# A change to a kernel

A Trainium2 kernel in raw Bass. Each change is traced through the code before it is run; then its result is given, and at the end why.

## The inputs

From the reference program:

~~~python
D_MODEL = 2048
BATCH = 1
SEQ = 256
DEPTH = 2
MIX_WIDTH = 2048
CONV_WIDTH = 1024
CONV_KERNEL = 31
MOBA_HEADS = 8
MOBA_HEAD_DIM = 128
MOBA_WIDTH = MOBA_HEADS * MOBA_HEAD_DIM
MOBA_BLOCK = 256
MOBA_TOPK = 3
MOBA_QCHUNK = 32
EVEN_IN = 3 * CONV_WIDTH + 4 * MOBA_WIDTH
DSA_HEADS = 16
DSA_HEAD_DIM = 128
DSA_WIDTH = DSA_HEADS * DSA_HEAD_DIM
Q_LORA = 512
KV_LORA = 256
IDX_HEADS = 16
IDX_DIM = 64
DSA_TOPK_MAX = 256
DSA_QCHUNK = 128
ODD_IN = Q_LORA + KV_LORA + IDX_DIM + IDX_HEADS + DSA_WIDTH
N_EVEN = (DEPTH + 1) // 2
N_ODD = DEPTH // 2
EPS = 1e-6
CHUNK = 64
N_MIXERS = 3
DA_HEAD_DIM = 128
DA_HEADS = D_MODEL // (2 * DA_HEAD_DIM)
DA_VALUE_DIM = 2 * DA_HEAD_DIM
Q_BLOCK = 128
S5_GROUP = 16
S5_GROUPS = D_MODEL // S5_GROUP
S5_STATE = 64
S5_DT_MIN = 0.001
S5_DT_MAX = 0.1
RET_QK_DIM = 256
RET_HEADS = D_MODEL // RET_QK_DIM
RET_V_DIM = 2 * RET_QK_DIM
ROPE_BASE = 10000.0
D_FF = 4 * D_MODEL
N_A = (DEPTH + N_MIXERS - 1) // N_MIXERS
N_C = DEPTH // N_MIXERS
def setup_inputs(seed=0):
    out = dict(first_inputs(seed))
    for name, value in second_inputs(seed + 1).items():
        if name != "x":
            out[name + "_2"] = value
    return out
def setup_inputs(seed=0):
    import zlib
    import numpy as np
    out = dict(_drawn_inputs(seed))
    spreads = {}
    factors = {'even_norm': 6.215,
     'even_b_glu': 7.424,
     'even_b_dw': 4.061,
     'even_conv_ln_g': 6.694,
     'even_conv_ln_b': 7.648,
     'even_b_pw': 4.753,
     'odd_norm': 3.673,
     'odd_q_norm': 5.036,
     'odd_kv_norm': 8.0,
     'odd_ik_ln_g': 5.045,
     'odd_ik_ln_b': 5.931,
     'norm_mlp_2': 2.677,
     'norm_final_2': 7.773,
     'a_subln_2': 3.842,
     'b_a_re_2': 64.0,
     'b_a_im_2': 35.128,
     'b_log_dt_2': 40.256,
     'b_b_re_2': 49.576,
     'b_b_im_2': 49.48,
     'b_c_re_2': 50.024,
     'b_c_im_2': 48.88}
    for name, (base, spread) in spreads.items():
        noise = np.random.default_rng([zlib.crc32(name.encode()), seed]).standard_normal(out[name].shape)
        drawn = base * np.exp(spread * noise) if base else spread * noise
        out[name] = jnp.asarray(drawn.astype(out[name].dtype))
    for name, factor in factors.items():
        out[name] = (out[name] * factor).astype(out[name].dtype)
    return out
~~~

## The kernel

This version passes the check below. Parts that the changes do not touch are left out, as marked.

~~~python
from contextlib import ExitStack
import itertools
import math
import numpy as np
import concourse.bass as bass
from concourse import mybir
ALU = mybir.AluOpType
ACT = mybir.ActivationFunctionType
AX = mybir.AxisListType
F32 = mybir.dt.float32
F32R = mybir.dt.float32r
I32 = mybir.dt.int32
# ... lines 13 to 15 left out
RS = 4
# ... lines 17 to 27 left out
NCOLS = _n
# ... lines 29 to 34 left out
    def up(self, key, by=1):
        self.n += by
        self.at[key] = self.n
        return self.sem, by
# ... lines 39 to 46 left out
def build_program(nc, t):
    top = ExitStack()
    signals = []
    def sb(name, shape, dt=F32, ctx=top):
        return ctx.enter_context(nc.sbuf_tensor(name, shape, dt))
    def sig(name):
        signals.append(Signal(top.enter_context(nc.semaphore(f"s_{name}"))))
        return signals[-1]
    RAW = sb("RAW", [128, NR, 2048])
    ctx = ExitStack()
# ... lines 57 to 64 stand in the diff
    WL = sb("WL", [128, RS, 1024], F32R, ctx)
    ctx.close()
    ctx = ExitStack()
    sb("pad_rd", [128, RS * 1024 - 1280], ctx=ctx)
    RD = [sb("RD2", [128, 2, 4, 160], ctx=ctx)]
    ctx.close()
    sb("places_wl", [128, RS, 1024])
    X = sb("X", [128, 2, D])
    sb("pad_a1", [128, 112])
    ctx = ExitStack()
    A1h = sb("A1h", [128, 16, 256], F32R, ctx)
    A1l = sb("A1l", [128, 16, 256], F32R, ctx)
    ctx.close()
    HT = sb("HT", [128, 16, 256])
    US = sb("US", [128, 64, 64])
    GU = US[:, :, :].rearrange("p (a b) c -> p a (b c)", b=4)
    CV = sb("CV", [128, 640])
    CID = sb("CID", [128, 256])
    ST = sb("ST", [128, 64])
    NS = sb("NS", [128, 64])
    DG = sb("DG", [128, 256])
    RB = sb("RB", [128, 256])
    G = [top.enter_context(nc.psum_tensor(f"G{i}", [128, 512], F32)) for i in range(4)]
    TB = [top.enter_context(nc.psum_tensor(f"T{i}", [128, 512], F32)) for i in range(4)]
    PARITY = CV[:, NCOLS:NCOLS + 2]
# ... lines 90 to 94 left out
    ctx = ExitStack()
# ... lines 96 to 115 left out
    ctx = ExitStack()
# ... lines 117 to 131 left out
    CQ, IK, IKT, IQ = zv(0, 2, 512), zv(1024, 2, 128), zv(1280, 256), zv(1536, 8, 256)
# ... lines 133 to 136 left out
    ctx = ExitStack()
# ... lines 138 to 155 left out
    TC = sb("TC", [128, 64, 64], ctx=ctxs)
    TS = sb("TS", [128, 64, 64], ctx=ctxs)
    LAM = sb("LAM", [128, 2, 8, 64], ctx=ctxs)
# ... lines 159 to 163 left out
    TCF, TSF = (t.rearrange("p a b -> p (a b)") for t in (TC[:, :, :], TS[:, :, :]))
    BR = [TCF[:, 1024 * i:1024 * i + 1024] for i in range(2)]
# ... lines 166 to 172 left out
    CDQ = [VAR5[:, 512 * i:512 * i + 512].rearrange("p (a b) -> p a b", b=128) for i in range(2)]
# ... lines 174 to 178 left out
    MAG = M4[:, :]
# ... lines 180 to 185 stand in the diff
        B = [(sb(f"Bh{i}0", [128, 8, 256], F32R, ctx), sb(f"Bl{i}0", [128, 8, 256], F32R, ctx))]
        RE = [sb(f"RE{i}{j}", [128, 512], ctx=ctx) for j in range(2)]
        SQ = [sb(f"SQ{i}{j}", [128, 512], ctx=ctx) for j in range(2)]
        B.append((sb(f"Bh{i}1", [128, 8, 256], F32R, ctx), sb(f"Bl{i}1", [128, 8, 256], F32R, ctx)))
        return [b[0] for b in B], [b[1] for b in B], RE, SQ
    ctx = ExitStack()
    MLP = [mlp_memory(0, ctx)]
    ctx.close()
# ... lines 194 to 204 stand in the diff
    A3h = sb("A3h", [128, 16, 256], F32R, ctx)
# ... lines 206 to 212 left out
    def col(name, i=0, n=1):
        return CV[:, COLS[name] + i:COLS[name] + i + n]
    def pairs(ap):
        return ap.rearrange("p (a b) -> p a b", b=256)
    chunks, SHAPE, first_chunk, STEPS, G_of = [], {}, {}, {}, {}
    turn = itertools.cycle((0, 2))
# ... lines 219 to 221 left out
        first_chunk[tag], STEPS[tag] = len(chunks), steps
# ... lines 223 to 228 left out
        first_chunk[tag] = len(chunks)
# ... lines 230 to 266 left out
    def mlp_weights(l):
        w1, w2 = t["mlp_w1_2"][l], t["mlp_w2_2"][l]
        for s in range(9):
# ... lines 270 to 272 left out
            if s > 0:
# ... lines 274 to 279 stand in the diff
    mlp_weights(1)
    halves = [(c, h) for c, ch in enumerate(chunks) if ch[2] for h in range(2)]
    half_of = {ch: n for n, ch in enumerate(halves)}
    def first_half(tag):
        return half_of[first_chunk[tag], 0]
    def last_half(tag):
        return first_half(tag) + SHAPE[tag][0] // 2 - 1
# ... lines 287 to 300 left out
    c_mk, c_kg, c_io, c_par = sig("c_mk"), sig("c_kg"), sig("c_io"), sig("c_par")
    raw_b, raw_c = [sig(f"raw_b{i}") for i in range(2)], [sig(f"raw_c{i}") for i in range(2)]
# ... lines 303 to 305 left out
    n_h = sig("n_h")
# ... lines 307 to 332 left out
    p_gen = sig("p_gen")
    sp_w, sp_r = sig("sp_w"), sig("sp_r")
    c_t, c_c = sig("c_t"), sig("c_c")
# ... lines 336 to 344 stand in the diff
    wt_t, wt_c = sig("wt_t"), sig("wt_c")
    f_mm, f_c = sig("f_mm"), sig("f_c")
# ... lines 347 to 349 left out
    scan = sig("scan")
    x_rot = sig("x_rot")
    x_sum = sig("x_sum")
    fd_mm = sig("fd_mm")
    y_mm = sig("y_mm")
    y_sum = sig("y_sum")
    gelu = sig("gelu")
    g_hi = sig("g_hi")
    g_low = sig("g_low")
# ... lines 359 to 361 left out
    def by_phase(b, m, j):
# ... lines 363 to 368 stand in the diff
        return (x_up if tag[:2] == "gg" else ev_d)[tag, 1]
    def head_out(h):
        return raw_read[first_chunk[f"uv{h // 8}"]] if h % 8 == 7 else o_t["o", h]
    def taken(tag, i):
        if tag == "s5_y":
            return y_sum[14 + i]
        if tag == "s5_w":
            return wt_c[15]
        return ev_a[tag, i] if (tag, i) in ev_a.at else ev_d[tag, i]
    FIRST = (("sq", 0), None, ("sq", 1), ("turn", 4), ("turn", 5), ("turn", 6), ("turn", 7), ("sq", 2), ("sq", 3),
             ("scale", 0), ("rows", 0))
    HEADS_E = [s for h in range(9) for s in ((("scores", h),) if h < 8 else ()) +
               ((("turn", h - 1), ("pv", h - 1)) if h else ())]
# ... lines 382 to 392 stand in the diff
        def step(n):
            for _ in range(n):
                next(side[0], None)
        def beside(steps):
            side[0] = itertools.chain(side[0], steps)
        def finish():
            for _ in side[0]:
                pass
        def mm(out, lhsT, rhs, start, stop):
            return e.matmul(out, lhsT, rhs, start=start, stop=stop, skip_group_check=True)
        def gemm(tag, Ah, Al, ready=None, soon=None):
            kts, N, fm, order = SHAPE[tag]
            B, pair = G_of[tag], G.index(G_of[tag][0]) // 2
            for i in range(2):
                if pair in on_pair:
                    e.wait_ge(*taken(on_pair[pair], i))
            on_pair[pair] = tag
            seen = 0
            for h in range(kts // 2):
                n = next(half)
                e.wait_ge(*w_lo[n])
                for j in range(2):
                    kt = order[h // 2] + 2 * (h % 2) + j
# ... lines 416 to 429 left out
                    else:
                        for i in range(2):
                            o = B[i][:, 0:N]
                            tk = slice(128 * i, 128 * i + 128)
# ... lines 434 to 451 left out
        def norm_block(ph, blk, tag):
            yield
            for p in (2 * blk, 2 * blk + 1):
                e.wait_ge(*x_ready(tag))
                norm_turn(ph, p)
                yield
# ... lines 458 to 468 left out
        for blk in range(2):
# ... lines 470 to 696 left out
        def outputs_a(i):
# ... lines 698 to 703 left out
            for h in hs:
# ... lines 705 to 713 left out
                mm(T[:, 256:512], pT[:, 256:384], v1, False, True).then_inc(*pv_mm.up(("a", h)))
# ... lines 715 to 725 left out
        for i in range(4):
# ... lines 727 to 730 left out
            gemm(f"av{i}", A1h, A1l)
            finish()
            beside(outputs_a(i))
        def ao_ready(kt):
            if kt % 2 == 0:
                e.wait_ge(*o_l["a", kt // 2])
        for i in range(4):
# ... lines 738 to 744 stand in the diff
                    for i in range(2):
                        gemm(f"m{l}u{s}{i}", Ah, Al, None if s or i else a_ready(f"m{l}"))
                if s > 0:
                    o = (s - 1) % 2
                    for i in range(4):
                        gemm(f"m{l}d{s - 1}{i}", Bh[o], Bl[o],
# ... lines 751 to 756 stand in the diff
                if n in C_STEPS:
                    q = C_STEPS.index(n)
                    e.wait_ge(*p_gen["cd", q])
                    if q:
                        e.wait_ge(*c_c[q - 1])
                    for i in range(2):
                        for c in range(4):
# ... lines 764 to 771 stand in the diff
                e.wait_ge(*wt_c[a - 1])
            else:
                for i in range(2):
                    e.wait_ge(*taken(on_pair[1], i))
            for i in range(2):
                for m in range(4):
# ... lines 778 to 786 stand in the diff
            tk.then_inc(*f_mm.up(a))
        def drive(a):
            T = TB[a % 2]
            e.wait_ge(*wt_c[a])
            e.wait_ge(*u_sc[a])
            if a >= 2:
                e.wait_ge(*b_rot[a - 2])
            for i in range(2):
                for m in range(4):
                    tk = mm(T[:, 256 * i + 64 * m:256 * i + 64 * m + 64], WT[a % 2][:, i, m, :], US[:, 4 * a + m, :],
                            True, True)
# ... lines 798 to 804 stand in the diff
        def readout(a):
# ... lines 806 to 831 stand in the diff
        mlp(1, A3h, A3l, None)
    def act(e):
        half, split, limit, side = itertools.count(), [0], [BEFORE_OO], [iter(())]
        def step(n):
            for _ in range(n):
                next(side[0], None)
        def beside(steps):
            side[0] = itertools.chain(side[0], steps)
# ... lines 840 to 842 left out
        def fn(out, in_, func, scale=1.0, bias=0.0):
            return e.activation(out, in_, func, scale=scale, bias=bias)
        def copy(out, in_, scale=1.0):
            return e.activation(out, in_, ACT.Copy, scale=scale, bias=0.0)
        def summed(out, in_, func, total, bias=0.0):
            return e.activation(out, in_, func, scale=1.0, bias=bias, accum_out=total)
        def split_next():
            n = split[0]
            split[0] += 1
            c, h = halves[n]
            N = chunks[c][1][1]
            if h == 0:
                e.wait_ge(*w_in[c % NR][c])
            if n >= RS:
                e.wait_ge(*w_read[n - RS])
            copy(WH[:, n % RS, 0:2 * N], RAW[:, c % NR, h * 2 * N:(h + 1) * 2 * N]).then_inc(*w_hi.up(n))
        def gemm(tag, soon=None):
            for h in range(SHAPE[tag][0] // 2):
                n = next(half)
                while split[0] < min(n + RS, limit[0], len(halves)):
                    split_next()
                if soon is not None and h == 1:
                    soon()
                step(STEPS[tag])
        def norm_high(ph, p, Ah, gains):
            T = pairs(TB[2 + p % 2][:, :])
            e.wait_ge(*n_t[ph, p])
            if ph == "s":
# ... lines 871 to 873 left out
                a.then_inc(*n_h.up((ph, p)))
                return
            copy(Ah[:, 2 * p, :], T[:, 0, :], gains(2 * p))
            copy(Ah[:, 2 * p + 1, :], T[:, 1, :], gains(2 * p + 1)).then_inc(*n_h.up((ph, p)))
        def squares(ph, blk, *ready):
            for w in ready:
                e.wait_ge(*w)
            for i in range(2):
                if blk:
# ... lines 883 to 891 stand in the diff
                    yield
        def root(tmp, m, key):
            e.wait_ge(*d_step[key, "mean"])
            fn(tmp, m, ACT.Sqrt).then_inc(*a_step.up((key, "root")))
        def exps(p, st, key):
# ... lines 897 to 905 left out
        def take_fm(tag, dst, c0):
            for i in range(2):
                e.wait_ge(*whole_bank(tag, i))
                copy(dst[:, c0 + 2 * i:c0 + 2 * i + 2, :], pairs(G_of[tag][i][:, :])).then_inc(*ev_a.up((tag, i)))
        def take_tm(tag, dst, n0, ready):
            for i in range(2):
# ... lines 912 to 914 left out
                copy(dst[:, i, n0:n0 + 512], G_of[tag][i][:, :], RC[i]).then_inc(*ev_a.up((tag, i)))
# ... lines 916 to 926 left out
        for blk in range(2):
# ... lines 928 to 1098 left out
        limit[0] = BEFORE_UV
# ... lines 1100 to 1168 left out
        def mlp_gain(l):
            return lambda k: col("norm_mlp", 16 * l + k)
        for i in range(4):
            gemm(f"ao{i}")
# ... lines 1173 to 1179 stand in the diff
                    for nb in range(2):
                        tag = f"m{l}u{s}{nb}"
                        gemm(tag)
                        for i in range(2):
                            k = 4 * nb + 2 * i
                            e.wait_ge(*whole_bank(tag, i))
                            if s or nb:
                                e.wait_ge(*(ev_d[f"m{l}u{s}0", i] if nb else ev_d[f"m{l}u{s - 1}1", i]))
                            fn(pairs(RE[i][:, :]), pairs(G_of[tag][i][:, :]), ACT.Relu).then_inc(*m_relu.up((tag, i)))
                            e.wait_ge(*ev_d[tag, i])
                            if s >= 2:
                                e.wait_ge(*w_read[last_half(f"m{l}d{s - 2}3")])
                            copy(Bh[s % 2][:, k:k + 2, :], pairs(SQ[i][:, :])).then_inc(*m_h.up((l, s, k // 2)))
                if s > 0:
# ... lines 1194 to 1205 stand in the diff
                if n - 8 in C_STEPS:
                    q = C_STEPS.index(n - 8)
                    e.wait_ge(*c_t[q])
                    if q:
                        e.wait_ge(*p_gen["r", 4 * q - 1])
                    for i in range(2):
                        T = TB[2 + i][:, :].rearrange("p (a b) -> p a b", b=32)
                        copy(CTM[i], T)
                        copy(CTD[i][0:64], T[0:64, :, 0:16])
                        a = copy(CTD[i][64:128], T[64:128, :, 16:32])
                    a.then_inc(*c_c.up(q))
                if n in T_STEPS:
                    yield from tables(T_STEPS.index(n))
                yield
        def tables(q):
            k, v = TS[:, 16 * q:16 * q + 16, :], TC[:, 16 * q:16 * q + 16, :]
            e.wait_ge(*t_arg[q, 0])
            e.activation(k, v, ACT.Copy, scale=1.0, bias=MAGIC).then_inc(*t_tab.up((q, 0)))
            e.wait_ge(*t_tab[q, 0])
            e.activation(k, k, ACT.Copy, scale=1.0, bias=-MAGIC).then_inc(*t_tab.up((q, 1)))
# ... lines 1226 to 1232 left out
                e.wait_ge(*d_step["hpi"])
# ... lines 1234 to 1241 stand in the diff
                e.wait_ge(*b_mm[a - 2])
            for i in range(2):
                c = copy(WT[a % 2][:, i, :, :], G[2 + i][:, :].rearrange("p (a b) -> p a b", b=128))
            c.then_inc(*wt_c.up(a))
        def within(a):
            e.wait_ge(*f_mm[a])
            if a >= 2:
# ... lines 1249 to 1261 stand in the diff
                o = GU[32 * m:32 * m + 32, 4 * q:4 * q + 4, :].rearrange("p a (k j) -> p a j k", j=4)[:, :, j, :]
                g = fn(o, YS[q % 2][32 * j:32 * j + 32, :, m, :], ACT.Gelu_apprx_tanh)
            g.then_inc(*gelu.up((q, m)))
# ... lines 1265 to 1285 stand in the diff
        e.wait_ge(*gelu[3, 3])
        e.dma_start(GR2[:, :], t["final2_row"]).then_inc(*c_row2.up("c", 16))
        for b in range(4):
            gemm(f"gl{b}")
            for i in range(2):
                e.wait_ge(*whole_bank(f"gl{b}", i))
                if b:
                    e.wait_ge(*x_up[f"gg{b - 1}", i])
                copy(VL[i][:, :], G_of[f"gl{b}"][i][:, :]).then_inc(*ev_a.up((f"gl{b}", i)))
# ... lines 1295 to 1303 left out
        for k, i in ((0, 0), (0, 1), (1, 0), (2, 0)):
            xs = X[:, i, 512 * k:512 * k + 512]
            e.wait_ge(*gain[k, i])
            copy(xs, xs, RC[i]).then_inc(*fin_a.up((k, i)))
    def dve(e):
        half, split, limit, side = itertools.count(), [0], [BEFORE_OO], [iter(())]
# ... lines 1310 to 1312 left out
        def beside(steps):
            side[0] = itertools.chain(side[0], steps)
# ... lines 1315 to 1317 left out
        def tt(out, a, b, op):
            return e.tensor_tensor(out, a, b, op)
# ... lines 1320 to 1328 left out
        def split_next():
            n = split[0]
            split[0] += 1
            c, h = halves[n]
            N = chunks[c][1][1]
            hi = WH[:, n % RS, 0:2 * N].bitcast(F32)
            e.wait_ge(*w_hi[n])
            tt(WL[:, n % RS, 0:2 * N], RAW[:, c % NR, h * 2 * N:(h + 1) * 2 * N], hi, ALU.subtract).then_inc(*w_lo.up(n))
        def gemm(tag, soon=None):
            for h in range(SHAPE[tag][0] // 2):
                n = next(half)
                while split[0] < min(n + RS, limit[0], len(halves)):
                    split_next()
                if soon is not None and h == 1:
                    soon()
                step(STEPS[tag])
# ... lines 1345 to 1351 left out
        def norm_block(ph, blk, Ah, Al, gains):
            yield
            for p in (2 * blk, 2 * blk + 1):
                if Al is not None:
                    norm_low(ph, p, Ah, Al, gains)
                yield
# ... lines 1358 to 1396 left out
        def accumulate(tag, n0, scale=None):
# ... lines 1398 to 1408 left out
        for blk in range(2):
# ... lines 1410 to 1644 left out
        limit[0] = BEFORE_UV
# ... lines 1646 to 1743 left out
        def mlp(l, ph, Ah, Al, gains, after=None):
            Bh, Bl, RE, SQ = MLP[l]
            for s in range(9):
                if s < 8:
                    for nb in range(2):
                        tag = f"m{l}u{s}{nb}"
                        gemm(tag)
                        for i in range(2):
                            k, R, S = 4 * nb + 2 * i, pairs(RE[i][:, :]), pairs(SQ[i][:, :])
                            e.wait_ge(*m_relu[tag, i])
                            if s or nb:
                                e.wait_ge(*m_l[(l, s, i) if nb else (l, s - 1, 2 + i)])
                            stt(S, pairs(G_of[tag][i][:, :]), 0.0, R, ALU.max, ALU.mult).then_inc(*ev_d.up((tag, i)))
                            e.wait_ge(*m_h[l, s, k // 2])
                            low(Bl[s % 2][:, k:k + 2, :], S, Bh[s % 2][:, k:k + 2, :]).then_inc(*m_l.up((l, s, k // 2)))
                if s > 0:
                    for i in range(4):
                        gemm(f"m{l}d{s - 1}{i}")
                        accumulate(f"m{l}d{s - 1}{i}", 512 * i, R2)
                        if s == 8:
                            beside(norm_block(ph, i, Ah, Al, gains) if after is None else after(i))
            finish()
            norm_scale(ph, 3)
        def exp_parts(z, out1, outm1):
            zc, k, kk, rr, p = aw[2:7]
            then(ts(zc, z, -87.3, 88.0, ALU.max, ALU.min))
            then(ts(k, zc, 1.4426950408889634, MAGIC, ALU.mult, ALU.add))
# ... lines 1771 to 1781 stand in the diff
            then(e.tensor_copy(kk, WI.bitcast(F32)))
            then(tt(p, p, kk, ALU.mult))
            if outm1 is not None:
# ... lines 1785 to 1788 left out
        def s5_params():
            LR, LI = col("a_re", 0, 64), col("a_im", 0, 64)
            dt, th, zr, em = aw[0], aw[1], aw[7], aw[8]
            yield from exp_parts(col("log_dt", 0, 64), dt, None)
            then(tt(zr, LR, dt, ALU.mult))
            yield from exp_parts(zr, MAG, em)
            then(tt(th, LI, dt, ALU.mult))
# ... lines 1796 to 1801 stand in the diff
            then(ts(f, f, 3.14159, -3.14159, ALU.min, ALU.max))
# ... lines 1803 to 1807 left out
            then(tt(t1, s2, s2, ALU.mult))
# ... lines 1809 to 1818 stand in the diff
            then(tt(cre, cre, den, ALU.mult))
            yield
            then(tt(cim, ni, LR, ALU.mult))
# ... lines 1822 to 1827 stand in the diff
            for i, (p, q, op) in enumerate(((B0, B1, ALU.subtract), (B1, B0, ALU.add))):
                for h in range(2):
# ... lines 1830 to 1836 stand in the diff
            e.memset(pw[0][0], 1.0)
# ... lines 1838 to 1843 stand in the diff
                then(tt(pw[n][0], pw[n][0], t1, ALU.subtract))
# ... lines 1845 to 1851 stand in the diff
            then(tt(M4[:, :], M4[:, :], M4[:, :], ALU.mult), "m4")
            then(ts(FQ, FQ, 4.0, None, ALU.mult), "fq4")
            yield
            for m in range(4):
                for j in range(4):
# ... lines 1857 to 1891 stand in the diff
            tt(W[:, 0, :], W[:, 0, :], Zz[:, 1, :], ALU.add).then_inc(*b_sum.up(a))
            e.wait_ge(*b_sum[a])
            e.wait_ge(*mg[a])
            for i in range(2):
# ... lines 1896 to 1903 stand in the diff
            q = a // 4
            e.wait_ge(*y_mm[a])
# ... lines 1906 to 1908 left out
            tt(YS[q % 2][:, a % 4, :, :], G[a % 2][:, 0:256].rearrange("p (a b) -> p a b", b=64), DU[a % 2],
               ALU.add).then_inc(*y_sum.up(a))
        def low_tiles(q):
            k = slice(4 * q, 4 * q + 4)
            e.wait_ge(*g_hi[q])
            tt(A1l[:, k, :], GU[:, k, :], A1h[:, k, :].bitcast(F32), ALU.subtract).then_inc(*g_low.up(q))
# ... lines 1915 to 1921 left out
        for a in range(18):
            if a >= 2:
                output(a - 2)
            if a < 16:
# ... lines 1926 to 1934 stand in the diff
            gemm(f"gl{b}")
# ... lines 1936 to 1944 left out
        def gains(k):
# ... lines 1946 to 1963 left out
    def pool(e):
# ... lines 1965 to 1976 left out
        for i in range(2):
            e.dma_start(BR[i], t["s5_b"][i]).then_inc(*raw_b[i].up("c", 16))
        def tt(out, a, b, op):
            return e.tensor_tensor(out, a, b, op)
        def products(x, y, at, m0):
# ... lines 1982 to 1987 left out
            tt(TP[3], y, lam[0], ALU.mult).then_inc(*p_gen.up("p"))
            e.wait_ge(*p_gen["p"])
        def sums(out, ops):
            for g in range(2):
                ps, cs = slice(64 * g, 64 * g + 64), slice(16 * g, 16 * g + 16)
                for i in range(2):
# ... lines 1994 to 1999 stand in the diff
        e.memset(KEEP[:, 0:1], 0.0).then_inc(*zeros.up("keep"))
        e.wait_ge(*d_step["lam5"])
        for a in range(16):
            m = slice(4 * a, 4 * a + 4)
            if a:
                e.wait_ge(*p_gen["w", a - 1])
# ... lines 2006 to 2008 left out
            sums(STW, (ALU.subtract, ALU.add)).then_inc(*p_gen.up(("w", a)))
            e.wait_ge(*p_gen["w", a])
            e.dma_start(SPW[a], STW).then_inc(*sp_w.up(a, 16))
            if a == 0:
# ... lines 2013 to 2029 stand in the diff
                e.wait_ge(*c_c[q])
                if q < 3:
                    masked(q + 1)
            if a:
                e.wait_ge(*p_gen["r", a - 1])
            else:
                e.wait_ge(*p_gen["w", 15])
# ... lines 2037 to 2041 left out
            sums(STR[:, :, :, 32:160], (ALU.add, ALU.subtract)).then_inc(*p_gen.up(("r", a)))
            e.wait_ge(*p_gen["r", a])
            e.dma_start(SPR[a], STR).then_inc(*sp_r.up(a, 16))
# ... lines 2045 to 2051 left out
        for q in range(4):
            m = slice(16 * q, 16 * q + 16)
            e.wait_ge(*t_tab[q, 1])
            tt(TS[:, m, :], TC[:, m, :], TS[:, m, :], ALU.subtract).then_inc(*t_arg.up((q, 1)))
        e.wait_ge(*w_read[last_half("m0d63")])
        e.wait_ge(*m_l[0, 7, 3])
        for i in range(2):
# ... lines 2059 to 2065 stand in the diff
                e.wait_ge(*y_sum[a - 2])
            tt(DU[a % 2], US[:, m, :], DST[:, m].unsqueeze(2).to_broadcast([128, 4, 64]), ALU.mult).then_inc(*du.up(a))
            if a >= 2:
                e.wait_ge(*scan[a - 2])
# ... lines 2070 to 2073 left out
        for a in range(16):
# ... lines 2075 to 2083 stand in the diff
        def load(c):
# ... lines 2085 to 2093 left out
        def matrices(a):
            if a < 2:
                e.wait_ge(*w_read[last_half("m0d63")])
                e.wait_ge(*m_l[0, 7, 3])
            else:
# ... lines 2099 to 2116 stand in the diff
        for k in (3, 0, 1, 2):
# ... lines 2118 to 2128 left out
    def _(eng):
        sp(eng)
    @block.gpsimd
    def _(eng):
        pool(eng)
    @block.scalar
    def _(eng):
        act(eng)
    @block.vector
    def _(eng):
        dve(eng)
    @block.tensor
    def _(eng):
# ... lines 2142 to 2195 left out
~~~

## The check

Each version is built for the chip and then run in the instruction-level simulator with its race detector on. The run must end, and the outputs must be finite and agree with the reference within bounds. A version can fail by a data race, a semaphore race, a deadlock, NaN or inf, wrong values, a read of memory that it has not written, or a refusal by the build. The simulator fills memory that was never written with NaN and refuses most reads of bytes that still belong to an earlier tile.

## Change 1, to the kernel above

~~~diff
--- before.py
+++ after.py
@@ -57,8 +57,8 @@
     WH = sb("WH", [128, RS, 1024], F32R, ctx)
     ctx.close()
     ctx = ExitStack()
-    WT = [sb(f"WT{i}", [128, 2, 4, 128], ctx=ctx) for i in range(2)]
-    WW = [sb(f"WW{i}", [128, 2, 256], ctx=ctx) for i in range(2)]
+    sb("pad_wt", [128, (RS - 1) * 1024], ctx=ctx)
+    WT = [sb("WT1", [128, 2, 4, 128], ctx=ctx)]
     ctx.close()
     sb("places_wh", [128, RS, 1024])
     ctx = ExitStack()
@@ -180,6 +180,7 @@
     FQ = ST[:, :]
     iota = CV[:, COLS["w_dw"]:COLS["w_dw"] + 64]
     HPI = NS[:, 20:21]
+    WT = [LAM[:, :, :, :].rearrange("p a b c -> p (a b c)").rearrange("p (a b c) -> p a b c", a=2, b=4)] + WT
     SPW = nc.dram_tensor("s5_w", (16, 128, 2, 4, 128), F32, kind="Internal").ap()
     SPR = nc.dram_tensor("s5_r", (16, 128, 2, 4, 160), F32, kind="Internal").ap()
     def mlp_memory(i, ctx):
@@ -194,11 +195,9 @@
     ctx = ExitStack()
     WB = [sb(f"WB{i}", [128, 2, 4, 128], ctx=ctx) for i in range(2)]
     FD = [sb(f"FD{i}", [128, 4, 128], ctx=ctx) for i in range(2)]
-    sb("pad_wb", [128, 512], ctx=ctx)
-    RD = [sb(f"RD{i}", [128, 2, 4, 160], ctx=ctx) for i in range(2)] + RD
+    RD = [sb(f"RD{i}", [128, 2, 4, 160], ctx=ctx) for i in range(2)] + RD + [sb("RD3", [128, 2, 4, 160], ctx=ctx)]
     ZZ = [sb(f"ZZ{i}", [128, 2, 256], ctx=ctx) for i in range(2)]
     XX = [sb(f"XX{i}", [128, 2, 2, 256], ctx=ctx) for i in range(2)]
-    XS = [sb(f"XS{i}", [128, 2, 4, 64], ctx=ctx) for i in range(2)]
     ctx.close()
     ctxs.close()
     ctx = ExitStack()
@@ -274,6 +273,7 @@
                 for i in range(4):
                     weights(f"m{l}d{s - 1}{i}", w2[1024 * (s - 1):1024 * s], 1024, 512 * i, steps=1)
     mlp_weights(0)
+    next(turn)
     for i in range(4):
         weights(f"gl{i}", t["b_w_glu_2"][0], 2048, 512 * i, steps=1)
         weights(f"gg{i}", t["b_w_glu_2"][0], 2048, 2048 + 512 * i, steps=1)
@@ -336,9 +336,8 @@
     t_arg = sig("t_arg")
     t_tab = sig("t_tab")
     w_back = [sig(f"w_back{i}") for i in range(2)]
-    r_back = [sig(f"r_back{i}") for i in range(3)]
-    stack = sig("stack")
-    stack3 = sig("stack3")
+    r_back = [sig(f"r_back{i}") for i in range(4)]
+    stack = [sig(f"stack{i}") for i in range(4)]
     u_sc = sig("u_sc")
     du = sig("du")
     mg = sig("mg")
@@ -363,6 +362,8 @@
         return HT[32 * m:32 * m + 32, 4 * b:4 * b + 4, 64 * j:64 * j + 64]
     def stacked(b, m, j):
         return US[32 * j:32 * j + 32, 16 * b + m:16 * b + 16:4, :]
+    def block_bank(a):
+        return G[a] if a < 2 else TB[2 + a % 2]
     def whole_bank(tag, i):
         return w_read[last_half(tag)] if i else bank0[tag]
     def x_ready(tag):
@@ -382,11 +383,11 @@
     LN_E = (("mean", 0), ("center", 0), ("center", 4), ("var", 0), ("out", 0), ("split", 0), ("out", 4), ("split", 4))
     PREP_O = ("cq", "ckv", "turn_cq", "ik", "turn_ckv", "turn_ik")
     TOP_O = [(s, i) for i in range(2) for s in (0, 2, 4, 6, "marks")] + [("mask", 0), ("mask", 1)]
-    C_STEPS = (92, 115, 138, 161)
-    T_STEPS = (200, 201, 202, 203)
+    C_STEPS = (96, 132, 156, 180)
+    T_STEPS = (219, 220, 221, 222)
     HEADS_O = [[(k, r - k) for k in (4, 3, 2, 1, 0) if 0 <= r - k < 16] for r in range(20)]
-    RESCALE = (("dots", 0), None, ("x", 0), None, ("sq", 0), ("x", 1), ("sq", 1), ("x", 2), ("sq", 2), ("x", 3),
-               ("sq", 3), ("exps", 0), ("scale", 0), None, ("rows", 0))
+    RESCALE = (("x", 0), ("sq", 0), ("x", 1), ("sq", 1), ("x", 2), ("sq", 2), ("x", 3), ("sq", 3), ("dots", 0), None,
+               ("exps", 0), ("scale", 0), None, ("rows", 0))
     BEFORE_OO, BEFORE_UV, BEFORE_GL = first_half("oo0"), first_half("oo0") + 6, first_half("gl0")
     def pe(e):
         half, side, on_pair = itertools.count(), [iter(())], {}
@@ -738,7 +739,7 @@
             gemm(f"ao{i}", A2ha, A2la, None if i else ao_ready)
             beside(norm_block("m0", i, f"ao{i}"))
         finish()
-        def mlp(l, Ah, Al, ph):
+        def mlp(l, Ah, Al, ph, last=None):
             Bh, Bl = MLP[l][0:2]
             for s in range(9):
                 if s < 8:
@@ -751,6 +752,8 @@
                              None if i else (lambda kt, s=s: kt % 2 or e.wait_ge(*m_l[l, s - 1, kt // 2])))
                         if s == 8 and ph is not None:
                             beside(norm_block(ph, i, f"m{l}d7{i}"))
+            if last is not None:
+                last()
             finish()
         def turn_c():
             for n in range(C_STEPS[3] + 1):
@@ -764,8 +767,6 @@
                             m = e.transpose(TB[2 + i][:, 128 * c:128 * c + 128], CDQ[i][:, c, :], IDENT)
                     m.then_inc(*c_t.up(q))
                 yield
-        beside(turn_c())
-        mlp(0, A1h, A1l, "s")
         def turn_w(a):
             e.wait_ge(*w_back[a % 2][a])
             if a:
@@ -778,9 +779,13 @@
                     tk = e.transpose(G[2 + i][:, 128 * m:128 * m + 128], WB[a % 2][:, i, m, :], IDENT)
             tk.then_inc(*wt_t.up(a))
         def within(a):
-            T, W, R = TB[2 + a % 2], WB[a % 2], RD[a % 3]
-            e.wait_ge(*r_back[a % 3][a])
-            e.wait_ge(*(f_c[a - 2] if a >= 2 else n_h["s", 6 + a]))
+            T, W, R = block_bank(a), WB[a % 2], RD[a % 4]
+            e.wait_ge(*w_back[a % 2][a])
+            e.wait_ge(*r_back[a % 4][a])
+            if a < 2:
+                e.wait_ge(*taken(on_pair[0], a))
+            else:
+                e.wait_ge(*(n_h["s", 4 + a] if a < 4 else f_c[a - 2]))
             for m in range(4):
                 for i in range(2):
                     tk = mm(T[0:32, 128 * m:128 * m + 128], W[:, i, m, 96:128], R[:, i, m, 0:128], i == 0, i == 1)
@@ -798,7 +803,8 @@
             tk.then_inc(*b_mm.up(a))
         def feed(a):
             e.wait_ge(*f_c[a])
-            e.wait_ge(*(y_sum[a - 2] if a >= 2 else taken(on_pair[0], a)))
+            if a >= 2:
+                e.wait_ge(*y_sum[a - 2])
             for m in range(4):
                 tk = mm(G[a % 2][:, 64 * m:64 * m + 64], FD[a % 2][:, m, :], US[:, 4 * a + m, :], m == 0, False)
             tk.then_inc(*fd_mm.up(a))
@@ -806,26 +812,30 @@
             e.wait_ge(*x_sum[a])
             for m in range(4):
                 for i in range(2):
-                    tk = mm(G[a % 2][:, 64 * m + 1:64 * m + 64], RD[a % 3][:, i, m, 32:160], XS[a % 2][:, i, m, 0:63],
+                    tk = mm(G[a % 2][:, 64 * m + 1:64 * m + 64], RD[a % 4][:, i, m, 32:160], ZZ[a % 2][:, i, 64 * m:64 * m + 63],
                             False, i == 1)
             tk.then_inc(*y_mm.up(a))
+        def first_blocks():
+            within(0)
+            within(1)
+        beside(turn_c())
+        mlp(0, A1h, A1l, "s", first_blocks)
         turn_w(0)
-        within(0)
         rows("s", TB[1])
-        for a in range(17):
-            if a < 16:
-                drive(a)
-            if a < 15:
+        turn_w(1)
+        for a in range(16):
+            drive(a)
+            if 1 <= a < 15:
                 turn_w(a + 1)
-            if a < 16:
-                feed(a)
-            if a < 15:
+            feed(a)
+            if 1 <= a < 15:
                 within(a + 1)
             if a:
                 readout(a - 1)
         on_pair[0], on_pair[1] = "s5_y", "s5_w"
         for i in range(4):
-            gemm(f"gl{i}", A1h, A1l, None if i else (lambda kt: kt % 4 or e.wait_ge(*g_low[kt // 4])))
+            gemm(f"gl{i}", A1h, A1l, None if i else (lambda kt: kt % 4 or e.wait_ge(*g_low[kt // 4])),
+                 None if i else (lambda: readout(15)))
             gemm(f"gg{i}", A1h, A1l)
             beside(norm_block("m1", i, f"gg{i}"))
         finish()
@@ -883,9 +893,11 @@
                     e.wait_ge(*n_sq[ph, blk - 1, i])
                 summed(TB[i][:, 0:512], X[:, i, 512 * blk:512 * blk + 512], ACT.Square,
                        NS[:, 4 * i + blk:4 * i + blk + 1]).then_inc(*n_sq.up((ph, blk, i)))
-        def norm_block(ph, blk, tag, Ah, gains):
+        def norm_block(ph, blk, tag, Ah, gains, between=None):
             squares(ph, blk, x_ready(tag))
             yield
+            if between is not None:
+                between()
             if Ah is not None:
                 for p in (2 * blk, 2 * blk + 1):
                     norm_high(ph, p, Ah, gains)
@@ -1173,7 +1185,7 @@
             beside(norm_block("m0", i, f"ao{i}", A1h, mlp_gain(0)))
         finish()
         root(NS[:, 10:12], NS[:, 8:10], "m0")
-        def mlp(l, ph, Ah, gains):
+        def mlp(l, ph, Ah, gains, last=None):
             Bh, Bl, RE, SQ = MLP[l]
             for s in range(9):
                 if s < 8:
@@ -1194,12 +1206,13 @@
                     for i in range(4):
                         gemm(f"m{l}d{s - 1}{i}")
                         if s == 8:
-                            beside(norm_block(ph, i, f"m{l}d7{i}", Ah, gains))
+                            beside(norm_block(ph, i, f"m{l}d7{i}", Ah, gains, last if i == 3 else None))
             finish()
-            root(NS[:, 10:12], NS[:, 8:10], ph)
+            if last is None:
+                root(NS[:, 10:12], NS[:, 8:10], ph)
         def params():
             for n in range(T_STEPS[3] + 1):
-                if n == 10:
+                if n == 22:
                     e.wait_ge(*d_step["fq"])
                     fn(aw[4], aw[3], ACT.Sin)
                     fn(aw[5], aw[3], ACT.Sin, 0.5).then_inc(*a_step.up("sin"))
@@ -1234,8 +1247,6 @@
             fn(k, k, ACT.Sin, 2 * math.pi * (1 - 2e-7))
             yield
             fn(v, v, ACT.Sin, -2 * math.pi, HPI).then_inc(*t_tab.up((q, 3)))
-        beside(params())
-        mlp(0, "s", HT, lambda k: col("norm_mix", 16 + k))
         def turned(a):
             e.wait_ge(*wt_t[a])
             if a >= 2:
@@ -1249,13 +1260,10 @@
                 e.wait_ge(*fd_mm[a - 2])
             elif a == 0:
                 e.wait_ge(*zeros["fd"])
+            T = block_bank(a)[0:32, :].rearrange("p (a b) -> p a b", b=128)
             for j in range(4):
-                c = copy(FD[a % 2][32 * j:32 * j + 32, :, 32 * j:128],
-                         TB[2 + a % 2][0:32, :].rearrange("p (a b) -> p a b", b=128)[:, :, 0:128 - 32 * j])
+                c = copy(FD[a % 2][32 * j:32 * j + 32, :, 32 * j:128], T[:, :, 0:128 - 32 * j])
             c.then_inc(*f_c.up(a))
-        def stack_last(m, j):
-            e.wait_ge(*n_h["s", 7])
-            copy(stacked(3, m, j), by_phase(3, m, j)).then_inc(*stack3.up((m, j)))
         def gelus(q, m):
             e.wait_ge(*y_sum[4 * q + 3])
             for j in range(4):
@@ -1265,21 +1273,27 @@
             if m == 3:
                 e.wait_ge(*gelu[q, 3])
                 copy(A1h[:, 4 * q:4 * q + 4, :], GU[:, 4 * q:4 * q + 4, :]).then_inc(*g_hi.up(q))
-        turned(0)
-        within(0)
+        def first_matrices():
+            root(NS[:, 10:12], NS[:, 8:10], "s")
+            turned(0)
+            within(0)
+        beside(params())
+        mlp(0, "s", HT, lambda k: col("norm_mix", 16 + k), first_matrices)
+        turned(1)
+        within(1)
         for a in range(17):
-            if a < 15:
+            if 1 <= a < 15:
                 turned(a + 1)
                 within(a + 1)
-            if a < 8:
-                stack_last(a // 2, 2 * (a % 2))
-                stack_last(a // 2, 2 * (a % 2) + 1)
+            if a == 12:
+                limit[0] = first_half("gl0") + 2
+                for _ in range(2):
+                    split_next()
             if a >= 5:
                 gelus((a - 5) // 4, (a - 5) % 4)
         limit[0] = len(halves)
         e.wait_ge(*fd_mm[15])
-        e.wait_ge(*scan[15])
-        for _ in range(RS):
+        for _ in range(RS - 2):
             split_next()
         for m in range(4):
             gelus(3, m)
@@ -1771,11 +1785,12 @@
             then(ts(k, k, -MAGIC, None, ALU.add))
             then(stt(rr, k, -0.693145751953125, zc, ALU.mult, ALU.add))
             then(stt(rr, k, -1.4286068203094172e-06, rr, ALU.mult, ALU.add))
+            yield
             then(ts(p, rr, 1.0 / 40320, 1.0 / 5040, ALU.mult, ALU.add))
             for f in (720, 120, 24, 6, 2, 1):
                 then(tt(p, p, rr, ALU.mult))
                 then(ts(p, p, 1.0 / f, None, ALU.add))
-                if f == 24:
+                if f in (120, 6, 1):
                     yield
             then(tt(p, p, rr, ALU.mult))
             then(ts(WI, k, 127.0, 8388608.0, ALU.add, ALU.mult))
@@ -1796,6 +1811,7 @@
             k, f = aw[2], aw[3]
             then(ts(k, th, 1.0 / (2 * math.pi), MAGIC, ALU.mult, ALU.add))
             then(ts(k, k, -MAGIC, None, ALU.add))
+            yield
             then(stt(f, k, -6.28125, th, ALU.mult, ALU.add))
             then(stt(f, k, -0.0019350051879882812, f, ALU.mult, ALU.add))
             then(stt(f, k, -3.019916050561733e-07, f, ALU.mult, ALU.add))
@@ -1809,10 +1825,12 @@
             then(tt(t1, t1, MAG, ALU.mult))
             then(stt(nr, t1, -2.0, em, ALU.mult, ALU.add))
             then(tt(ni, MAG, s1, ALU.mult))
+            yield
             then(tt(den, LR, LR, ALU.mult))
             then(tt(t1, LI, LI, ALU.mult))
             then(tt(den, den, t1, ALU.add))
             then(e.reciprocal(den, den))
+            yield
             then(tt(cre, nr, LR, ALU.mult))
             then(tt(t1, ni, LI, ALU.mult))
             then(tt(cre, cre, t1, ALU.add))
@@ -1822,6 +1840,7 @@
             then(tt(t1, nr, LI, ALU.mult))
             then(tt(cim, cim, t1, ALU.subtract))
             then(tt(cim, cim, den, ALU.mult))
+            yield
             e.wait_ge(*raw_b[0]["c"])
             e.wait_ge(*raw_b[1]["c"])
             B0, B1 = (b.rearrange("p (a b) -> p a b", b=16) for b in BR)
@@ -1830,7 +1849,9 @@
                     hs = slice(32 * h, 32 * h + 32)
                     cr, ci = (v[:, hs].unsqueeze(2).to_broadcast([128, 32, 16]) for v in (cre, cim))
                     tt(T1, p[:, hs, :], cr, ALU.mult)
+                    yield
                     then(tt(T2, q[:, hs, :], ci, ALU.mult))
+                    yield
                     then(tt(BB[i][:, hs, :], T1, T2, op), "bb")
                     yield
             pw = [(LAM[:, 0, n, :], LAM[:, 1, n, :]) for n in (3, 4, 5, 6, 7)]
@@ -1838,6 +1859,7 @@
             e.memset(pw[0][1], 0.0)
             then(ts(pw[1][0], nr, 1.0, None, ALU.add))
             then(e.tensor_copy(pw[1][1], ni))
+            yield
             for n, (x, y) in ((2, (1, 1)), (3, (2, 1)), (4, (2, 2))):
                 then(tt(t1, pw[x][1], pw[y][1], ALU.mult))
                 then(tt(pw[n][0], pw[x][0], pw[y][0], ALU.mult))
@@ -1845,7 +1867,7 @@
                 then(tt(t1, pw[x][0], pw[y][1], ALU.mult))
                 then(tt(pw[n][1], pw[x][1], pw[y][0], ALU.mult))
                 then(tt(pw[n][1], pw[n][1], t1, ALU.add))
-            yield
+                yield
             for n in range(3):
                 e.tensor_copy(LAM[:, :, n, :], LAM[:, :, 6 - n, :]).then_inc(*d_step.up("lam5"))
             then(tt(M4[:, :], M4[:, :], M4[:, :], ALU.mult))
@@ -1857,35 +1879,23 @@
                     e.tensor_copy(DST[32 * j:32 * j + 32, m:64:4], col("b_d", 0, 16)[32 * m:32 * m + 32, :]).then_inc(
                         *d_step.up("dst"))
                     yield
-        def every_other():
-            for _ in s5_params():
-                yield
-                yield
-        beside(every_other())
-        def stacks(b):
-            yield
-            yield
-            if b == 3:
-                return
-            for h in range(2):
-                e.wait_ge(*n_h["s", 2 * b + 1])
-                for m in (2 * h, 2 * h + 1):
-                    for j in range(4):
-                        c = e.tensor_copy(stacked(b, m, j), by_phase(b, m, j))
-                c.then_inc(*stack.up(b))
-                yield
+        def params():
+            for _ in range(6):
+                yield
+            yield from s5_params()
+        beside(params())
         e.memset(HPI, math.pi / 2).then_inc(*d_step.up("hpi"))
-        mlp(0, "s", None, None, None, stacks)
+        mlp(0, "s", None, None, None, lambda b: ())
         def rot(v, a):
             return v[:, 4 * a:4 * a + 4, :].rearrange("p a b -> p (a b)").unsqueeze(1).to_broadcast([128, 2, 256])
         def chain(a):
-            n, B, W, Zz = a % 2, pairs(TB[a % 2][:, :]), WW[a % 2], ZZ[a % 2]
+            n, B, W, Zz = a % 2, pairs(TB[a % 2][:, :]), XX[a % 2][:, 0, :, :], ZZ[a % 2]
             e.wait_ge(*b_mm[a])
             if a >= 2:
-                e.wait_ge(*scan[a - 2])
-            tt(W[:, :, :], B, rot(TC, a), ALU.mult)
+                e.wait_ge(*x_sum[a - 2])
+            tt(W, B, rot(TC, a), ALU.mult)
             if a >= 2:
-                e.wait_ge(*x_rot[a - 2])
+                e.wait_ge(*y_mm[a - 2])
             tt(Zz[:, :, :], B, rot(TS, a), ALU.mult).then_inc(*b_rot.up(a))
             e.wait_ge(*b_rot[a])
             tt(W[:, 1, :], W[:, 1, :], Zz[:, 0, :], ALU.subtract)
@@ -1896,8 +1906,6 @@
                 d = e.tensor_tensor_scan(Zz[:, i, :], MG[n], W[:, i, :], 0.0, ALU.mult, ALU.add)
             d.then_inc(*scan.up(a))
             e.wait_ge(*scan[a])
-            if a >= 2:
-                e.wait_ge(*x_sum[a - 2])
             tt(XX[n][:, 0, :, :], Zz[:, :, :], rot(TC, a), ALU.mult)
             tt(XX[n][:, 1, :, :], Zz[:, :, :], rot(TS, a), ALU.mult).then_inc(*x_rot.up(a))
         def output(a):
@@ -1926,9 +1934,12 @@
                 chain(a)
             if a in (9, 13, 17):
                 low_tiles((a - 9) // 4)
+            if a in (14, 15):
+                limit[0] = first_half("gl0") + 2
+                split_next()
             if a == 16:
                 limit[0] = len(halves)
-                for _ in range(RS):
+                for _ in range(RS - 2):
                     split_next()
         low_tiles(3)
         for b in range(4):
@@ -1994,6 +2005,14 @@
                     d = tt(out[ps, i, :, :].rearrange("p a (b c) -> p a b c", c=32)[:, :, :, cs],
                            TP[2 * i][ps], TP[2 * i + 1][ps], ops[i])
             return d
+        def masked(q):
+            for i in range(2):
+                e.wait_ge(*raw_c[i]["c"])
+                v = BR[i].rearrange("p (a b) -> p a b", b=64)[:, 4 * q:4 * q + 4, :]
+                for g in range(2):
+                    d = e.tensor_scalar(CDQ[i][:, :, 64 * g:64 * g + 64], v, PARITY[:, g:g + 1], 1.0 - 2 * i,
+                                        ALU.mult, ALU.mult)
+            d.then_inc(*p_gen.up(("cd", q)))
         e.memset(STW, 0.0).then_inc(*zeros.up("st"))
         e.memset(KEEP[:, :], 1.0).then_inc(*zeros.up("st"))
         e.wait_ge(*zeros["st"])
@@ -2013,17 +2032,10 @@
                 for i in range(2):
                     e.dma_start(BR[i], t["s5_c"][i]).then_inc(*raw_c[i].up("c", 16))
                 e.memset(STR, 0.0).then_inc(*zeros.up("str"))
-        e.wait_ge(*c_par["c"])
+            if a == 4:
+                e.wait_ge(*c_par["c"])
+                masked(0)
         e.wait_ge(*zeros["str"])
-        def masked(q):
-            for i in range(2):
-                e.wait_ge(*raw_c[i]["c"])
-                v = BR[i].rearrange("p (a b) -> p a b", b=64)[:, 4 * q:4 * q + 4, :]
-                for g in range(2):
-                    d = e.tensor_scalar(CDQ[i][:, :, 64 * g:64 * g + 64], v, PARITY[:, g:g + 1], 1.0 - 2 * i,
-                                        ALU.mult, ALU.mult)
-            d.then_inc(*p_gen.up(("cd", q)))
-        masked(0)
         for a in range(16):
             q, m = a // 4, slice(4 * (a % 4), 4 * (a % 4) + 4)
             if a % 4 == 0:
@@ -2059,7 +2071,7 @@
             e.memset(FD[i][:, :, :], 0.0).then_inc(*zeros.up("fd"))
         def inputs(a):
             m = slice(4 * a, 4 * a + 4)
-            e.wait_ge(*(stack3[3, 3] if a >= 12 else stack[a // 4]))
+            e.wait_ge(*stack[a // 4][3, 3])
             tt(US[:, m, :], US[:, m, :], RBS[:, :].unsqueeze(1).to_broadcast([128, 4, 64]), ALU.mult).then_inc(*u_sc.up(a))
             e.wait_ge(*u_sc[a])
             if a >= 2:
@@ -2075,9 +2087,7 @@
             if a < 15:
                 inputs(a + 1)
             e.wait_ge(*x_rot[a])
-            if a >= 2:
-                e.wait_ge(*y_mm[a - 2])
-            x, z = XS[a % 2], XX[a % 2][:, :, :, :].rearrange("p i h (a b) -> p i h a b", b=64)
+            x, z = ZZ[a % 2][:, :, :].rearrange("p i (a b) -> p i a b", b=64), XX[a % 2][:, :, :, :].rearrange("p i h (a b) -> p i h a b", b=64)
             tt(x[:, 0, :, :], z[:, 0, 0], z[:, 1, 1], ALU.subtract)
             tt(x[:, 1, :, :], z[:, 0, 1], z[:, 1, 0], ALU.add).then_inc(*x_sum.up(a))
     def sp(e):
@@ -2099,18 +2109,34 @@
                 e.wait_ge(*f_mm[a - 2])
             e.wait_ge(*sp_w[a])
             e.dma_start(WB[a % 2][:, :, :, :], SPW[a]).then_inc(*w_back[a % 2].up(a, 16))
-            if a >= 3:
-                e.wait_ge(*y_mm[a - 3])
+            if a >= 4:
+                e.wait_ge(*y_mm[a - 4])
             elif a == 2:
                 e.wait_ge(*w_read[last_half("m0d73")])
             e.wait_ge(*sp_r[a])
-            e.dma_start(RD[a % 3][:, :, :, :], SPR[a]).then_inc(*r_back[a % 3].up(a, 16))
+            e.dma_start(RD[a % 4][:, :, :, :], SPR[a]).then_inc(*r_back[a % 4].up(a, 16))
+        def stacks(b):
+            e.wait_ge(*n_h["s", 2 * b + 1])
+            for m in range(4):
+                for j in range(4):
+                    e.dma_start(stacked(b, m, j), by_phase(b, m, j)).then_inc(*stack[b].up((m, j), 16))
         for c in range(2, len(chunks)):
             if c == first_chunk["gl0"]:
-                for a in range(2):
+                matrices(0)
+                matrices(1)
+                stacks(0)
+                stacks(1)
+            if c == first_chunk["gl0"] + 1:
+                stacks(2)
+            if c == first_chunk["gl0"] + 2:
+                stacks(3)
+                for a in range(2, 6):
+                    matrices(a)
+            if c == first_chunk["gl0"] + 3:
+                for a in range(6, 10):
                     matrices(a)
             if c == first_chunk["gg0"]:
-                for a in range(2, 16):
+                for a in range(10, 16):
                     matrices(a)
             load(c)
         ov = t["out"][0].rearrange("(i p) n -> p i n", p=128)
~~~

### Trace

1. The diff in order.
- `WT`: slot 1 moves to the last 1024 floats of WH, slot 0 onto LAM. WW is gone.
- Overlay: the pad and XS go, RD3 arrives, and RD0, RD1, ZZ and XX move.
- `next(turn)` moves the bank pair of gl/gg.
- Semaphores: `r_back` becomes 4; `stack` becomes 4 DMA semaphores; `stack3` goes.
- `block_bank`: blocks 0 and 1 in G[0] and G[1].
- `C_STEPS`, `T_STEPS` and RESCALE are retimed.
- PE: `within(0)` and `within(1)` run at the end of `mlp(0)`, before `turn_w(0)`, `rows`, `turn_w(1)`; `readout(15)` goes inside gl0.
- ACT: root, `turned(0)` and `within(0)` run between the squares and `norm_high` of block 3; two splits come early.
- DVE: more yields, no stacking, W lies in XX, two splits early.
- Pool: `masked(0)` earlier; x goes to ZZ.
- SP: RD is modulo 4; stacking becomes DMAs; `matrices` is spread over the loads.

2. Overlay space. New floats: WB 2048, FD 1024, RD0/RD1/RD3 3840, ZZ 1024, XX 2048, in all 9984. Old: 10240. No growth.

3. Does RD3 land on live MLP data? From the region start, RD3 covers 5632-6912: the end of SQ and the first 768 floats of Bh01. `m0d7x` reads Bh01. For a = 3 there is no branch, but SP passed `e.wait_ge(*w_read[last_half("m0d73")])` in `matrices(2)`, earlier on its own stream. ZZ and XX (6912-9984) are first written by `chain(0)` after `b_mm[0]`, whose matmul follows m0d73 on PE. Both orders hold.

4. WT1 is WH slot 3 and RD2 is the last 1280 floats of WL, so the end of slot 2 and all of slot 3. Two early splits use slots 0 and 1 if `first_half("gl0")` is a multiple of 4; the counts are left out. The later ACT splits wait `fd_mm[15]`, behind `drive(15)` on PE. The later DVE splits at a = 16 follow `output(14)`, which waits `y_mm[14]`, the last read of RD2. `w_hi` protects the rest.

5. Can `turned(0)` write LAM while Pool still reads it? `first_matrices` is chained behind `params()`, whose tables wait `t_arg[q, 0]`. The producer of that key is in omitted lines, so this stays undecided. Nothing printed shows a conflict.

6. PSUM for early blocks. `within(0)` and `within(1)` write G[0] and G[1] after `taken(on_pair[0], a)`. `feed(a)` waits `f_c[a]`, ACT's read of that bank, before overwriting. Blocks 2 and 3 use TB[2] and TB[3] after `n_h["s", 6]` and `n_h["s", 7]`, matching `TB[2 + p % 2]`. From a = 4, `f_c[a - 2]` guards them. Four m per bank are completed one after another (i = 0 starts, i = 1 adds), so the per-bank clearing of the written bits does no harm.

7. Does ACT's new order deadlock? `first_matrices` waits the mean, then `wt_t[0]`. PE reaches `turn_w(0)` after `finish()`, whose turns 6 and 7 need only `n_h` 4 and 5, done by block 2. `within(0)` on ACT needs `f_mm[0]`, issued earlier, and Pool's FD zeros. Then `norm_high` 6 and 7 run. No cycle is found. With gl0 on pair 1 its wait is `wt_c[15]`, so `readout(15)` can still be issued inside it; the bank count itself is in omitted lines.

8. Stacking DMAs: each b issues 16 transfers of [32, 4, 64] adding 16 each, and `inputs` waits `stack[a // 4][3, 3]` = 256, the full total, so all data has landed. HT and US share bytes with A1h and A1l; `n_h["s", ...]` lies after the MLP reads, and `g_hi` writes lie after `u_sc`.

9. XX and ZZ reuse: `chain` waits `x_sum[a - 2]` before W and `y_mm[a - 2]` before Zz. Pool writes x into ZZ after `x_rot[a]`, when DVE has read Zz for the last time. `readout` reads ZZ after `x_sum[a]`. Sound for a = 0, 2 and 15.

10. WB reuse. What protects WB[a % 2] from `matrices(a)`? Only `e.wait_ge(*f_mm[a - 2])` and `sp_w[a]`. WB[a % 2] has two PE readers: `within` (columns 96:128) and `turn_w` (all 128 columns). Formerly PE ran `turn_w(a)` before `within(a)`, so `f_mm[a]` covered both. Now `within(0)` and `within(1)` come first, so `f_mm[0]` and `f_mm[1]` no longer cover `turn_w(0)` or `turn_w(1)`.

11. Is a = 2 saved otherwise? `matrices(2)` follows `stacks(3)`, which waits `n_h["s", 7]`. ACT issues that after `turned(0)`, which waited `wt_t[0]`. So `turn_w(0)` has finished before WB[0] is refilled. That pair is ordered.

12. Is a = 3 saved? SP's waits up to the WB[1] refill are: `n_h["s", 7]`, then `f_mm[0]`, `sp_w[2]`, `w_read[last_half("m0d73")]`, `sp_r[2]`, `f_mm[1]`, `sp_w[3]`. `wt_t[1]` is met only by `turned(1)`, after ACT's MLP, thus after `n_h["s", 7]`. PE issues `turn_w(1)` after `turn_w(0)` and `rows("s", TB[1])`, and further waits `wt_c[0]`; none of it precedes anything SP waits for. Loads issued before `matrices(3)` reach gl0 + 1 at most; the body of `load` is omitted, but by its RAW-slot role it looks back to MLP chunks, which precede `turn_w(1)`.

13. So `e.dma_start(WB[1], SPW[3])` and the eight transposes of `turn_w(1)` reading WB[1] have no order. SP can issue the refill right after `n_h["s", 7]` while PE is held in `rows`, which depends on DVE's scale chain. `turn_w(1)`'s own wait on `w_back[1][1]` (16) is already met and holds nothing back. The Trainium skill's DMA page leaves ordering to semaphore waits, and none exists here. From a = 4 on, `turn_w(2)` again precedes `within(2)`, so `f_mm` covers later blocks.

14. Weighing: the certain missing order is the refill of WB[1] for block 3 against the transpose for block 1. A detector sees it whatever the timing; wrong values would be only a consequence. The omitted parity and LAM producer are weaker doubts. The forecast is a data race on WB[1].

Verdict before the run: it fails with a data race (chance of passing: 8 in 100).

### Result

The version failed with a data race.

~~~text
RaceCondition: Single-core race (core 0)
WRITE(WB1) without proper synchronization with prior op READ(WB1) which is PE instruction #12312, but this WRITE is only synchronized with PE instructions through #12309. The current op is SDMA packets on HWDGE queue of SP (qSPDynamicHW) engines 0,1,2,3,4,5,6,7,8,9,10,11,12,13,14,15 (#392 on engine 0).
Prior Instruction I-24595 :  PE Matmult wait:S[s_wt_c]>=1 out=[dt.float32@G2_set:[[512, 128], [1, 128]]] in=[dt.float32@CID_set:[[256, 128], [1, 128]], dt.float32@WB1_set:[[1024, 128], [1, 128]]] start_tensor_calc=True stop_tensor_calc=True is_transpose=True tile_size=(128, 128) tile_position=(0, 0) 
Current Instruction I-780 :  SP DMACopy wait:S[s_sp_w]>=64 out=[dt.float32@WB1_set:[[1024, 128], [1, 1024]]] in=[dt.float32@s5_w_set+393216:[[1024, 128], [1, 1024]]] queue=qSPDynamicHW mode=Copy oob_is_err=True cce_op=AluOpType.bypass single_packet=False ant_dge_precooked=True  update:S[s_w_back1]+=16
~~~

## Trying a fix

Steps 10 to 13 already found this fault. The message's WRITE(WB1) with wait `s_sp_w>=64` is the refill in `matrices(3)`; the transpose that reads WB1 and writes G2 belongs to `turn_w(1)`. SP is ordered only through PE #12309, before prior #12312. SP needs the missing `wt_t[a - 2]`.

~~~diff
--- before.py
+++ after.py
@@ -2108,4 +2108,5 @@
             else:
                 e.wait_ge(*f_mm[a - 2])
+                e.wait_ge(*wt_t[a - 2])
             e.wait_ge(*sp_w[a])
             e.dma_start(WB[a % 2][:, :, :, :], SPW[a]).then_inc(*w_back[a % 2].up(a, 16))
~~~

Both PE readers of `WB[a % 2]` now finish before its refill, whichever comes first. `turn_w(1)` needs `w_back[1][1]`, `wt_c[0]` and the row scale, none of which rests on `matrices(3)`, and `matrices(4)` already waits `f_mm[2]`, later on PE, so a deadlock is unlikely. The later waits add no new order. What remains is a second fault hidden behind the first, above all in the omitted LAM waits and in the parity of the early split slots. Chance of passing: 80 in 100.

The patched version passed the check.

The run confirms that the added `e.wait_ge(*wt_t[a - 2])` cures the fault in the simulator; the patched version was not run on a chip. It gives up no part of the change, only the refill of `WB[1]` ahead of `turn_w(1)`, which was the fault. For the other blocks the order was already there. Another place would be PE, with `turn_w(0)` and `turn_w(1)` ahead of `within(0)` and `within(1)`, but that would take back some of the new order, and it was not run.

## Why change 1 failed

A refill must be ordered after every earlier reader of the buffer, and a wait on one reader covers the other only if that other comes first. The passing kernel had the same `f_mm[a - 2]` line, but PE issued `turn_w(a)` before `within(a)`, and MATMULs complete in program order (Trainium skill, tensor engine).

A chip would be exposed too: the skill's overview calls unsynced concurrent access a real hazard.

The trace in hindsight. Steps 10 to 13 decided it. One sentence of step 12 is false as written: "none of it precedes anything SP waits for". `turn_w(0)` and `wt_c[0]` both come before `n_h["s", 7]`, since ACT runs `turned(0)` ahead of `norm_high` 7, and step 11 itself says so for `turn_w(0)`. `turn_w(1)` does not come before it, so the conclusion stands. In step 7, "need only `n_h` 4 and 5" leaves out the printed `e.wait_ge(*x_ready(tag))` ahead of each turn; ACT's squares of block 3 wait for the same count before `turned(0)`, so this adds no cycle.

Recounted: 9984 and 10240 floats, RD3 at 5632-6912, 256 for the stack semaphores, eight transposes.

Step 5 (producer of `t_arg[q, 0]`), step 7 (turns 6 and 7, bank pair) and the slot parity in step 4 rested on left-out lines. The pass of the patched version settles these for the check only, and it showed no second fault.

To carry over. When an edit reorders two readers of one buffer on an engine, check that the refill is still ordered after the reader that now comes last, by its own wait or through other waits, especially for the first trips moved out of the loop.
